# A change to a kernel

A Trainium2 kernel in raw Bass for eight cores. Each change is traced through the code before it is run; then its result is given, and at the end why.

## The inputs

From the reference program:

~~~python
D_MODEL = 1024
BATCH = 8
SEQ = 2048
DEPTH = 1
HEAD_DIM = 64
N_HEADS_A = 8
N_KV_A = 2
N_HEADS_B = 8
N_KV_B = 2
WIDTH_A = N_HEADS_A * HEAD_DIM
WIDTH_B = N_HEADS_B * HEAD_DIM
MIX_WIDTH = WIDTH_A + WIDTH_B
KV_A = N_KV_A * HEAD_DIM
KV_B = N_KV_B * HEAD_DIM
SPLIT_SIZES = (WIDTH_A, KV_A, KV_A, WIDTH_A, WIDTH_B, KV_B, KV_B, WIDTH_B)
IN_COLS = sum(SPLIT_SIZES)
Q_BLOCK = 128
WINDOW = 128
GRID_W = 64
ROPE_THETA = 10000.0
N_BUCKETS = 32
MAX_DISTANCE = 128
EPS = 1e-6
MASK_VALUE = -1e30
def setup_inputs(seed: int = 0) -> dict:
    key = jax.random.key(seed)
    ks = jax.random.split(key, 14)
    f32 = jnp.float32
    x = jax.random.normal(ks[0], (BATCH, SEQ, D_MODEL), f32)
    c = jax.random.normal(ks[1], (BATCH, D_MODEL), f32)
    w_ada = jax.random.normal(ks[2], (DEPTH, D_MODEL, 3 * D_MODEL), f32) * (0.3 * D_MODEL ** -0.5)
    b_ada = jax.random.normal(ks[3], (DEPTH, 3 * D_MODEL), f32) * 0.01
    g_pre = 1.0 + 0.05 * jax.random.normal(ks[4], (DEPTH, D_MODEL), f32)
    g_post = 1.0 + 0.05 * jax.random.normal(ks[5], (DEPTH, D_MODEL), f32)
    w_in = jax.random.normal(ks[6], (DEPTH, D_MODEL, IN_COLS), f32) * D_MODEL ** -0.5
    qn_a = 1.0 + 0.05 * jax.random.normal(ks[7], (DEPTH, HEAD_DIM), f32)
    kn_a = 1.0 + 0.05 * jax.random.normal(ks[8], (DEPTH, HEAD_DIM), f32)
    sink_b = jax.random.normal(ks[9], (DEPTH, N_HEADS_B), f32)
    w_out = jax.random.normal(ks[10], (DEPTH, MIX_WIDTH, D_MODEL), f32) * MIX_WIDTH ** -0.5
    rel_table = jax.random.normal(ks[11], (N_BUCKETS, N_HEADS_B), f32) * 0.5
    return {"x": x, "c": c, "w_ada": w_ada, "b_ada": b_ada, "g_pre": g_pre,
            "g_post": g_post, "w_in": w_in, "qn_a": qn_a, "kn_a": kn_a,
            "sink_b": sink_b, "w_out": w_out, "rel_table": rel_table}
~~~

## The kernel

This version passes the check below. Parts that the changes do not touch are left out, as marked.

~~~python
import contextlib
import numpy as np
import concourse.bass as bass
import concourse.mybir as mybir
from concourse.bass_utils import run_bass_kernel_spmd
F32 = mybir.dt.float32
BF16 = mybir.dt.bfloat16
AF = mybir.ActivationFunctionType
ALU = mybir.AluOpType
AX = mybir.AxisListType
S = 2048
D = 1024
NT = 16
KC = 8
EPS = 1e-6
N_CORES = 8
def _t5_bucket(rel):
    nb = 16
    max_exact = 8
    ret = (rel > 0).astype(np.int32) * nb
    n = np.abs(rel)
    nf = np.maximum(n, max_exact).astype(np.float32)
    large = max_exact + (np.log(nf / np.float32(max_exact)) / np.float32(np.log(128 / max_exact)) * np.float32(nb - max_exact)).astype(np.int32)
    large = np.minimum(large, nb - 1)
    return ret + np.where(n < max_exact, n, large)
def _constants():
# ... lines 27 to 34 left out
    rope = np.tile(np.concatenate([cos_a, cos_b, sin_a, sin_b], axis=1), (4, 1)).astype(np.float32)
# ... lines 36 to 46 left out
def build_program():
    nc = bass.Bass("TRN2", target_bir_lowering=False)
    def din(name, shape):
        return nc.dram_tensor(name, list(shape), F32, kind="ExternalInput").ap()
    x_d = din("x", [S, D])
    cT_d = din("cT", [128, 8])
    wada_d = din("w_ada", [D, 3 * D])
    badaT_d = din("b_adaT", [128, 24])
    bgate_d = din("b_gate", [1, D])
    gpreT_d = din("g_preT", [128, 8])
    gpost_d = din("g_post", [1, D])
    win_d = din("w_in", [D, 2560])
    gains_d = din("gains", [128, 4])
    sink_d = din("sink", [1, 8])
    rel_d = din("rel_table", [32, 8])
    wout_d = din("w_out", [D, D])
    rope_d = din("rope", [128, 192])
    onehot_d = din("onehot", [32, 512])
    madd8_d = din("madd8", [8, 512])
    cbf_d = din("cbf", [128, 384])
    out_d = nc.dram_tensor("out", [S, D], F32, kind="ExternalOutput").ap()
    scr_t = nc.dram_tensor("scr", [8, 128, 512], F32, kind="Internal")
    scr_d = scr_t.ap()
    wada_v = wada_d.rearrange("(kc p) n -> p kc n", p=128)
    win_v = win_d.rearrange("(kc p) n -> p kc n", p=128)
    wout_v = wout_d.rearrange("(kc p) n -> p kc n", p=128)
    x_v = x_d.rearrange("(b p) d -> b p d", p=128)
    out_v = out_d.rearrange("(b p) d -> b p d", p=128)
    with contextlib.ExitStack() as stack:
        TOTAL_WORDS = 52880
        big = stack.enter_context(nc.sbuf_tensor("big", [128, TOTAL_WORDS], F32))
        psum = stack.enter_context(nc.psum_tensor("psum", [128, 8, 512], F32))
        def sem(name):
            return stack.enter_context(nc.semaphore(name))
        off = [0]
        def region(words):
            o = off[0]
            off[0] += words
            return o
# ... lines 86 to 98 left out
        assert off[0] <= TOTAL_WORDS
        def f32v(o, n, parts=slice(0, 128)):
            return big[parts, o:o + n]
        def bf16v(o, nwords, parts=slice(0, 128)):
            return big[parts, o:o + nwords].bitcast(BF16)
        hT = bf16v(o_hT, 8192).rearrange("p (k t) -> p k t", k=8)
        GT = bf16v(o_G, 8192).rearrange("p (k t) -> p k t", k=8)
        QKA = bf16v(o_QKA, 5120).rearrange("p (k t) -> p k t", k=5)
        QB = bf16v(o_QB, 4096).rearrange("p (k t) -> p k t", k=4)
        KB = bf16v(o_KB, 1024)
        V = bf16v(o_V, 2048).rearrange("p (b d) -> p b d", b=16)
        BT = f32v(o_BT, 3072).rearrange("p (h j) -> p h j", h=8)
        GG = f32v(o_GG, 1024)
# ... lines 112 to 116 left out
        SLOT_KB, SLOT_QB, SLOT_GB = 7, (8, 9, 10, 11), (0, 1, 2, 3)
        SLOT_GA = (4, 5, 6, 4)
        SLOT_WO = (0, 1, 5, 6, 2, 3, 7, 8)
        sm = [o_SM]
        def small(words):
            o = sm[0]
            sm[0] += words
            return o
# ... lines 125 to 131 left out
        modT = f32v(small(16), 16)
        a1 = f32v(small(8), 8)
        ss1 = f32v(small(16), 16)
        rstd1 = f32v(small(16), 16)
# ... lines 136 to 150 left out
        NXT = len(xt)
# ... lines 152 to 162 left out
        oh = big[0:32, o_BT + 8:o_BT + 520]
        frow = big[0:8, o_BT + 520:o_BT + 1032]
        madd = big[0:8, o_BT + 1032:o_BT + 1544]
        PT = [bf16v(o_A + i * 512, 512).rearrange("p (u q) -> p u q", u=2) for i in range(4)]
        Os = f32v(o_A + 2048, 512)
        Rs = f32v(o_A + 2560, 512)
        etmp = [f32v(o_A + 3072 + i * 512, 512) for i in range(2)]
        s4 = [f32v(o_B + i * 1536, 1536).rearrange("p (h j) -> p h j", h=4) for i in range(2)]
        P4 = [bf16v(o_B + 3072 + i * 768, 768).rearrange("p (h j) -> p h j", h=4) for i in range(2)]
        PTB = [bf16v(o_B + 4608 + i * 1536, 1536).rearrange("p (b q) -> p b q", b=24) for i in range(2)]
        ytile = [f32v(o_QKA + i * 1024, 1024) for i in range(3)]
        xr = [f32v(o_QB + i * 1024, 1024) for i in range(3)]
        junk5 = PT[0]
        def bank(b, parts=slice(0, 128)):
            return psum[parts, b, :]
        def bank_bf(b):
            return psum[:, b, :].bitcast(BF16)
        lo, hi = slice(0, 64), slice(64, 128)
        d_c, d_bada, d_gpre, d_gains, d_rope = sem("d_c"), sem("d_bada"), sem("d_gpre"), sem("d_gains"), sem("d_rope")
        d_rel, d_oh, d_madd, d_sink, d_cbf = sem("d_rel"), sem("d_oh"), sem("d_madd"), sem("d_sink"), sem("d_cbf")
        d_scr, d_bt, d_bgate, d_gpost = sem("d_scr"), sem("d_bt"), sem("d_bgate"), sem("d_gpost")
        d_wada = [sem(f"d_wada{i}") for i in range(4)]
        d_wgate = sem("d_wgate")
        d_xt = [sem(f"d_xt{i}") for i in range(NXT)]
        d_wqk, d_wv = sem("d_wqk"), sem("d_wv")
        d_slot = [sem(f"d_slot{i}") for i in range(12)]
        d_wo = [sem(f"d_wo{i}") for i in range(8)]
        d_shuf = [sem(f"d_shuf{i}") for i in range(12)]
        d_ptb = [sem(f"d_ptb{i}") for i in range(2)]
        d_xr = [sem(f"d_xr{i}") for i in range(3)]
        d_out = [sem(f"d_out{i}") for i in range(3)]
        s_init, s_cexp, s_cact, s_mod, s_a1 = sem("s_init"), sem("s_cexp"), sem("s_cact"), sem("s_mod"), sem("s_a1")
        s_sq1, s_ln1, s_rstd, s_xn, s_T, s_hT = sem("s_sq1"), sem("s_ln1"), sem("s_rstd"), sem("s_xn"), sem("s_T"), sem("s_hT")
        s_rtab, s_brow, s_frow, s_nsink = sem("s_rtab"), sem("s_brow"), sem("s_frow"), sem("s_nsink")
        s_rmm, s_rsq, s_rss, s_rln, s_rrq = sem("s_rmm"), sem("s_rsq"), sem("s_rss"), sem("s_rln"), sem("s_rrq")
        s_rt, s_radd, s_rst = sem("s_rt"), sem("s_radd"), sem("s_rst")
        s_v, s_vev, s_pf, s_pfe = sem("s_v"), sem("s_vev"), sem("s_pf"), sem("s_pfe")
        s_qk, s_exp, s_pv, s_apc, s_ap = sem("s_qk"), sem("s_exp"), sem("s_pv"), sem("s_apc"), sem("s_ap")
        s_f, s_kq, s_tanh, s_gt = sem("s_f"), sem("s_kq"), sem("s_tanh"), sem("s_gt")
        s_g1, s_gr, s_g2, s_gg = sem("s_g1"), sem("s_gr"), sem("s_g2"), sem("s_gg")
        s_bqk, s_ttr, s_bts, s_bex, s_bes = sem("s_bqk"), sem("s_ttr"), sem("s_bts"), sem("s_bex"), sem("s_bes")
        s_bden, s_br, s_bn, s_bpv, s_bo = sem("s_bden"), sem("s_br"), sem("s_bn"), sem("s_bpv"), sem("s_bo")
        s_bp0 = sem("s_bp0")
        s_y, s_ysq, s_yln, s_yrstd, s_yt, s_yadd = sem("s_y"), sem("s_ysq"), sem("s_yln"), sem("s_yrstd"), sem("s_yt"), sem("s_yadd")
        def rope_banks(r):
            return (2, 3) if r % 2 == 0 else (4, 5)
        def n_rt(r):
            return 11 * (r // 3) + (0, 3, 7)[r % 3]
        pre_jobs = [("kb", 0, 0), ("qb", 0, 0), ("qb", 1, 0), ("qb", 2, 0), ("qb", 3, 0), ("kb", 0, 1)]
        itersA = [(hp, qc, kb) for hp in range(4) for qc in range(4) for kb in range(NT)]
        nA = len(itersA)
        def a_banks(i):
            return (0, 1) if i % 2 == 0 else (2, 3)
# ... lines 216 to 226 left out
        for nt in range(1, 4):
# ... lines 228 to 237 left out
        before = {}
# ... lines 239 to 241 left out
        for i, k, a, b in jobs:
            kind = "kq" if k in ("kb", "qb") else "g" if k in ("ga", "gb") else k
            number[(k, a, b)] = count.get(kind, 0)
            count[kind] = count.get(kind, 0) + 1
            if k not in ("bqk", "bpv", "g1", "g2"):
                number[("f", k, a, b)] = count.get("f", 0)
                count["f"] = count.get("f", 0) + 1
            if k == "bqk":
                before[(k, a, b)] = (last_in[6], last_in[7])
                last_in[6] = last_in[7] = (k, a, b)
            else:
                bank_of[(k, a, b)] = 6 + turn
                before[(k, a, b)] = last_in[6 + turn]
                last_in[6 + turn] = (k, a, b)
                turn = 1 - turn
        def keys(n):
            return (1 if n == 0 else 0), (2 if n == NT - 1 else 3)
        def sp_program(e):
            e.dma_start(out=c_sb, in_=cT_d).then_inc(d_c, 16)
            e.dma_start(out=badaT, in_=badaT_d).then_inc(d_bada, 16)
            e.dma_start(out=gpreT, in_=gpreT_d).then_inc(d_gpre, 16)
            for tb in range(4):
                e.dma_start(out=xt[tb], in_=x_v[tb]).then_inc(d_xt[tb], 16)
            e.dma_start(out=ropec, in_=rope_d).then_inc(d_rope, 16)
            e.dma_start(out=gains, in_=gains_d).then_inc(d_gains, 16)
            e.dma_start(out=rel33, in_=rel_d).then_inc(d_rel, 16)
            e.dma_start(out=oh, in_=onehot_d).then_inc(d_oh, 16)
            e.dma_start(out=madd, in_=madd8_d).then_inc(d_madd, 16)
            e.dma_start(out=sinkb, in_=bass.AP(sink_d.tensor, 0, [[0, 128], [1, 8]])).then_inc(d_sink, 16)
            e.wait_ge(d_wada[2], 16)
            for tb in range(4, NXT):
                e.dma_start(out=xt[tb], in_=x_v[tb]).then_inc(d_xt[tb], 16)
            for nt in range(4):
                for tb in range(NXT + 4 * nt, min(NXT + 4 * nt + 4, NT)):
                    e.wait_ge(s_xn, tb - NXT + 1)
                    e.dma_start(out=xt[tb % NXT], in_=x_v[tb]).then_inc(d_xt[tb % NXT], 16)
                for r in range(3 * nt, 3 * nt + 3):
                    sp_shuffle(e, r, nt)
                if nt == 1:
                    e.wait_ge(s_frow, 1)
                    e.dma_start(out=scr_d, in_=frow.unsqueeze(1).broadcast_to([8, 128, 512])).then_inc(d_scr, 16)
                if nt == 2:
                    e.wait_ge(d_scr, 16)
                    e.dma_start(out=BT, in_=bass.AP(scr_t, 127, [[511, 128], [65536, 8], [1, 384]])).then_inc(d_bt, 16)
            e.dma_start(out=GG[0:1, :], in_=gpost_d).then_inc(d_gpost, 16)
            for n in range(NT):
                for hb in range(2):
                    e.wait_ge(s_bn, 2 * n + hb + 1)
                    if n == 0:
                        e.wait_ge(s_bp0, hb + 1)
                    if n >= 2:
                        e.wait_ge(s_bpv, n - 1)
                    e.dma_start_transpose(out=PTB[n % 2][:, 12 * hb:12 * hb + 12, :], in_=P4[hb].rearrange("p h j -> p (h j)")).then_inc(d_ptb[hb], 16)
                if n == 11:
                    e.wait_ge(s_gt, number[("gb", 3, 3)] + 1)
                    e.dma_start(out=grow, in_=bgate_d).then_inc(d_bgate, 16)
            for tb in range(3):
                e.dma_start(out=xr[tb], in_=x_v[tb]).then_inc(d_xr[tb], 16)
            for tb in range(NT):
                e.wait_ge(s_yadd, tb + 1)
                e.dma_start(out=out_v[tb], in_=ytile[tb % 3]).then_inc(d_out[tb % 3], 16)
                if tb + 3 < NT:
                    e.dma_start(out=xr[tb % 3], in_=x_v[tb + 3]).then_inc(d_xr[tb % 3], 16)
            for i in range(3):
                e.wait_ge(d_out[i], 16 * len(range(i, NT, 3)))
        def sp_shuffle(e, r, nt):
            tsl = slice(nt * 512, (nt + 1) * 512)
            st = stage[r % 2]
            e.wait_ge(s_rst, r + 1)
            for q in range(4):
                if r % 3 == 0:
                    d0 = 64 * (q % 2) + 32 * (q // 2)
                    e.dma_start(out=QKA[d0:d0 + 32, 4, tsl], in_=st[32 * q:32 * q + 32, 0, :]).then_inc(d_shuf[r], 16)
                else:
                    for s in range(2):
                        d0 = 64 * (q // 2) + 32 * s
                        e.dma_start(out=QKA[d0:d0 + 32, 2 * (r % 3 - 1) + q % 2, tsl], in_=st[32 * q:32 * q + 32, s, :]).then_inc(d_shuf[r], 16)
        def pool_program(e):
            e.dma_start(out=cbf, in_=cbf_d).then_inc(d_cbf, 16)
            for cb in range(4):
                e.dma_start(out=wab[cb], in_=wada_v[:, :, cb * 512:(cb + 1) * 512]).then_inc(d_wada[cb], 16)
            e.dma_start(out=Wqkv[:, :, 0:640], in_=win_v[:, :, 0:640]).then_inc(d_wqk, 16)
            e.dma_start(out=Wqkv[:, :, 640:896], in_=win_v[:, :, 640:896]).then_inc(d_wv, 16)
# ... lines 325 to 327 left out
            for tab, a0 in ((cosT, 0), (sinT, 96)):
                e.tensor_tensor(out=tab.rearrange("p (r c) -> p r c", r=32), in0=ropec[:, a0:a0 + 32].unsqueeze(2).broadcast_to([128, 32, 64]),
                                in1=ropec[:, a0 + 32:a0 + 96].unsqueeze(1).broadcast_to([128, 32, 64]), op=ALU.mult).then_inc(s_rtab, 1)
            for r in range(12):
                pool_rope(e, r)
# ... lines 333 to 356 left out
        def pool_rope(e, r):
            a, b = t1[r % 2], t2[r % 2]
            e.wait_ge(s_rt, n_rt(r + 1))
            if r >= 1 and r % 3 < 2:
                e.wait_ge(s_radd, 2 * r)
            if r % 3 == 0:
                e.tensor_tensor(out=a[lo, 0, :], in0=a[lo, 0, :], in1=b[lo, 0, :], op=ALU.subtract).then_inc(s_radd, 1)
                e.wait_ge(s_radd, 2 * r + 1)
                e.tensor_tensor(out=a[hi, 0, :], in0=a[hi, 0, :], in1=b[hi, 0, :], op=ALU.add).then_inc(s_radd, 1)
            else:
                e.tensor_tensor(out=a[:, 0, :], in0=a[:, 0, :], in1=b[:, 0, :], op=ALU.subtract).then_inc(s_radd, 1)
                e.tensor_tensor(out=a[:, 1, :], in0=a[:, 1, :], in1=b[:, 1, :], op=ALU.add).then_inc(s_radd, 1)
        def pool_b_norm(e, n, hb):
            c0, c1 = keys(n)
            jsl = slice(128 * c0, 128 * c1)
            i0 = 8 * n + 4 * hb
            e.wait_ge(s_br, 2 * n + hb + 1)
            if n == 0:
                e.memset(P4[hb][:, :, 0:128], 0.0).then_inc(s_bp0, 1)
            if n >= 1:
                e.wait_ge(d_ptb[hb], 16 * n)
            e.tensor_tensor(out=P4[hb][:, :, jsl], in0=s4[hb][:, :, jsl], in1=den[:, i0:i0 + 4].unsqueeze(2).broadcast_to([128, 4, 128 * (c1 - c0)]),
                            op=ALU.mult).then_inc(s_bn, 1)
        def pe_program(e):
            e.wait_ge(d_rel, 16)
            e.wait_ge(d_oh, 16)
            e.matmul(bank(6, slice(0, 8)), rel33, oh, start=True, stop=True).then_inc(s_brow, 1)
            e.wait_ge(d_cbf, 16)
            pe_transpose(e, 0, (0, 1))
            e.wait_ge(s_cact, 4)
            for cb in range(4):
                e.wait_ge(d_wada[cb], 16)
                for j in range(4):
                    fc = cb * 4 + j
                    for kc in range(KC):
                        mm = e.matmul(bank(7)[:, fc:fc + 1], wab[cb][:, kc, j * 128:(j + 1) * 128], cact_bf[:, kc:kc + 1],
                                      start=(kc == 0), stop=(kc == KC - 1))
                mm.then_inc(s_mod, 1)
            pe_transpose(e, 0, (2, 3))
            e.wait_ge(s_frow, 1)
            for nt in range(4):
                r = 3 * nt
                pe_rope_proj(e, r, nt)
                pe_rope_proj(e, r + 1, nt)
                pe_rope_sum(e, r)
                pe_v(e, 2 * nt)
                pe_rope_proj(e, r + 2, nt)
                pe_rope_sum(e, r + 1)
                pe_v(e, 2 * nt + 1)
                if nt < 3:
                    pe_transpose(e, nt + 1, (0, 1))
                    pe_rope_sum(e, r + 2)
                    pe_transpose(e, nt + 1, (2, 3))
                else:
                    pe_pre(e, 0)
                    pe_rope_sum(e, r + 2)
                    for i in range(1, len(pre_jobs)):
                        pe_pre(e, i)
            pe_a_qk(e, 0)
            pe_a_qk(e, 1)
            for i in range(nA):
                if i + 2 < nA:
                    pe_a_qk(e, i + 2)
                pe_a_pv(e, i)
                for k, a, b in aux[i]:
                    if k == "bqk":
                        pe_b_qk(e, a, b)
                    elif k == "bpv":
                        pe_b_pv(e, a)
                    elif k == "g1":
                        pe_gate(e, a)
                    elif k == "g2":
                        pe_gate_bcast(e, a)
                    else:
                        pe_feat(e, k, a, b)
            for ch in range(8):
                e.wait_ge(d_wo[ch], 16)
            for tb in range(NT):
                pe_out(e, tb)
        def pe_transpose(e, nt, fills):
            for f in fills:
                tps = bank_bf(f % 2).rearrange("p (k t) -> p k t", k=2)
                if 4 * nt + f >= 2:
                    e.wait_ge(s_hT, 2 * (4 * nt + f - 1))
                for i in range(4):
                    e.wait_ge(s_xn, 4 * nt + i + 1)
                    for k in range(2):
                        kc = 2 * f + k
                        mm = e.transpose(tps[:, k, i * 128:(i + 1) * 128], xn[i][:, kc * 128:(kc + 1) * 128], ident_bf)
                mm.then_inc(s_T, 1)
        def pe_rope_proj(e, r, nt):
            ba, bb = rope_banks(r)
            tsl = slice(nt * 512, (nt + 1) * 512)
            if r == 0:
                e.wait_ge(d_wqk, 16)
            if r % 3 == 0:
                e.wait_ge(s_hT, 8 * (nt + 1))
            if r >= 2:
                e.wait_ge(s_rt, n_rt(r - 1))
                e.wait_ge(s_rsq, r - 1)
            if r % 3 == 0:
                cols = ((ba, 0),)
            else:
                c0 = 128 + 256 * (r % 3 - 1)
                cols = ((ba, c0), (bb, c0 + 128))
            for b, c0 in cols:
                for kc in range(KC):
                    mm = e.matmul(bank(b), Wqkv[:, kc, c0:c0 + 128], hT[:, kc, tsl], start=(kc == 0), stop=(kc == KC - 1))
            mm.then_inc(s_rmm, 1)
        def pe_rope_sum(e, r):
            e.wait_ge(s_rsq, r + 1)
            if r >= 1:
                e.wait_ge(s_rln, r)
            if r % 3 == 0:
                e.matmul(bank(6), sel_k, sq[r % 2][:, 0, :], start=True, stop=True).then_inc(s_rss, 1)
            else:
                e.matmul(bank(6), sel_q, sq[r % 2][:, 0, :], start=True, stop=False)
                e.matmul(bank(6), sel_q, sq[r % 2][:, 1, :], start=False, stop=True).then_inc(s_rss, 1)
        def pe_v(e, i):
            if i == 0:
                e.wait_ge(d_wv, 16)
                e.wait_ge(s_a1, 1)
            if i >= 1:
                e.wait_ge(s_vev, i)
            for half in range(2):
                tb = 2 * i + half
                for kc in range(KC):
                    mm = e.matmul(bank(7)[:, half * 256:(half + 1) * 256], hT[:, kc, tb * 128:(tb + 1) * 128], Wqkv[:, kc, 640:896],
                                  start=(kc == 0), stop=(kc == KC - 1))
            mm.then_inc(s_v, 1)
        def pe_pre(e, i):
            k, j, nt = pre_jobs[i]
            slot = SLOT_KB if k == "kb" else SLOT_QB[j]
            if nt == 0:
                e.wait_ge(d_slot[slot], 16)
            if i < 2:
                e.wait_ge(s_hT, 32)
            if i >= 2:
                e.wait_ge(s_pfe, i - 1)
            for kc in range(KC):
                mm = e.matmul(bank(i % 2), wslot[slot][:, kc, :], hT[:, kc, nt * 512:(nt + 1) * 512], start=(kc == 0), stop=(kc == KC - 1))
            mm.then_inc(s_pf, 1)
        def pe_a_qk(e, i):
            hp, qc, kb = itersA[i]
            sL, sU = a_banks(i)
            if hp == 0 and qc == 0 and kb % 4 == 0:
                e.wait_ge(d_shuf[3 * (kb // 4)], 64)
            if hp % 2 == 0 and kb == 0:
                e.wait_ge(d_shuf[3 * qc + 1 + hp // 2], 128)
            if i == 0:
                e.wait_ge(s_pfe, 6)
            if i == 1:
                e.wait_ge(s_rt, n_rt(11))
                e.wait_ge(s_rsq, 11)
            if i >= 2:
                e.wait_ge(s_exp, i - 1)
            qsl, ksl = slice(qc * 512, (qc + 1) * 512), slice(kb * 128, (kb + 1) * 128)
            e.matmul(bank(sL), QKA[lo, 4, ksl], QKA[lo, hp, qsl], start=True, stop=True)
            e.matmul(bank(sU), QKA[hi, 4, ksl], QKA[hi, hp, qsl], start=True, stop=True).then_inc(s_qk, 1)
# ... lines 516 to 549 left out
        def pe_feat(e, k, j, nt):
# ... lines 551 to 559 left out
            else:
                slot = SLOT_GA[j]
                if nt == 0:
                    e.wait_ge(d_slot[slot], 32 if j == 3 else 16)
            pe_wait_aux_bank(e, (k, j, nt), b)
            for kc in range(KC):
                mm = e.matmul(bank(b), wslot[slot][:, kc, :], hT[:, kc, nt * 512:(nt + 1) * 512], start=(kc == 0), stop=(kc == KC - 1))
            mm.then_inc(s_f, 1)
        def pe_gate(e, n):
            b = bank_of[("g1", n, 0)]
            e.wait_ge(d_wgate, 16 * (n + 1))
            pe_wait_aux_bank(e, ("g1", n, 0), b)
            for kc in range(KC):
                mm = e.matmul(bank(b, slice(0, 1)), cact_bf[:, kc:kc + 1], wgate[:, kc, :], start=(kc == 0), stop=(kc == KC - 1))
            mm.then_inc(s_g1, 1)
        def pe_gate_bcast(e, n):
            b = bank_of[("g2", n, 0)]
            pe_wait_aux_bank(e, ("g2", n, 0), b)
            e.wait_ge(s_gr, 2 * n + 2)
            e.matmul(bank(b), ones_f[0:1, :], grow[:, n * 512:(n + 1) * 512], start=True, stop=True).then_inc(s_g2, 1)
# ... lines 580 to 595 left out
        def pe_b_pv(e, n):
            b = bank_of[("bpv", n, 0)]
            c0, c1 = keys(n)
            pt = PTB[n % 2].rearrange("p (g u j c) q -> p g u j c q", g=2, u=2, j=2)
            pe_wait_aux_bank(e, ("bpv", n, 0), b)
            for hb in range(2):
                e.wait_ge(d_ptb[hb], 16 * (n + 1))
            for c in range(c0, c1):
                for u, parts in ((0, lo), (1, hi)):
                    mm = e.matmul(bank(b, parts), V[:, n - 1 + c, 128 + 64 * u:192 + 64 * u], pt[:, :, u, :, c, :], start=(c == c0), stop=(c == c1 - 1))
            mm.then_inc(s_bpv, 1)
        def pe_out(e, tb):
            b0 = 0 if tb % 2 == 0 else 2
            if tb % 4 == 0:
                e.wait_ge(s_ap, 6 * (13 + tb // 4))
                e.wait_ge(s_bo, min(tb + 4, NT))
            if tb < 2:
                e.wait_ge(s_exp, nA - 1 + tb)
            if tb >= 2:
                e.wait_ge(s_yt, tb - 1)
            for n in range(2):
                for ch in range(8):
                    mm = e.matmul(bank(b0 + n), GT[:, ch, tb * 128:(tb + 1) * 128], woslot[SLOT_WO[ch]][:, n * 512:(n + 1) * 512],
                                  start=(ch == 0), stop=(ch == 7))
            mm.then_inc(s_y, 1)
        def act_program(e):
            e.wait_ge(d_c, 16)
            e.activation(out=e_sb, in_=c_sb, func=AF.Exp, scale=-1.0).then_inc(s_cexp, 1)
            e.wait_ge(s_init, 6)
            act_x(e, 0)
            for nt in range(4):
                r = 3 * nt
                act_rope_sq(e, r)
                act_rope_sq(e, r + 1)
                act_rope_rq(e, r)
                if nt < 3:
                    act_x(e, nt + 1)
                act_v(e, 2 * nt)
                act_rope_sq(e, r + 2)
                act_rope_rq(e, r + 1)
                act_v(e, 2 * nt + 1)
                act_rope_rq(e, r + 2)
            for i in range(len(pre_jobs)):
                act_pre(e, i)
            for i in range(nA + 4):
                if i < nA:
                    act_a_exp(e, i)
                if 2 <= i < nA + 2:
                    for k, a, b in aux[i - 2]:
                        if k in ("ga", "gb"):
                            act_tanh(e, k, a, b)
                if 3 <= i < nA + 3:
                    for k, a, b in aux[i - 3]:
                        if k == "bqk":
                            act_b_exp(e, a, b)
            for tb in range(NT):
                b0 = 0 if tb % 2 == 0 else 2
                yps = psum[:, b0:b0 + 2, :]
                e.wait_ge(s_y, tb + 1)
                e.activation(out=junk5, in_=yps, func=AF.Square, accum_out=ss5[:, tb:tb + 1]).then_inc(s_ysq, 1)
                e.wait_ge(s_ysq, tb + 1)
                e.activation(out=rstd5[:, tb:tb + 1], in_=ss5[:, tb:tb + 1], func=AF.Ln, scale=1.0 / D, bias=4 * EPS).then_inc(s_yln, 1)
                e.wait_ge(s_yln, tb + 1)
                e.activation(out=rstd5[:, tb:tb + 1], in_=rstd5[:, tb:tb + 1], func=AF.Exp, scale=-0.5).then_inc(s_yrstd, 1)
        def act_x(e, nt):
            for tb in range(4 * nt, 4 * nt + 4):
                e.wait_ge(d_xt[tb % NXT], 16 * (tb // NXT + 1))
                if tb >= 1:
                    e.wait_ge(s_sq1, tb)
                e.activation(out=junk, in_=xt[tb % NXT], func=AF.Square, accum_out=ss1[:, tb:tb + 1]).then_inc(s_sq1, 1)
            bsl = slice(4 * nt, 4 * nt + 4)
            e.wait_ge(s_sq1, 4 * nt + 4)
            e.activation(out=rstd1[:, bsl], in_=ss1[:, bsl], func=AF.Ln, scale=1.0 / D, bias=EPS).then_inc(s_ln1, 1)
            e.wait_ge(s_ln1, nt + 1)
            e.activation(out=rstd1[:, bsl], in_=rstd1[:, bsl], func=AF.Exp, scale=-0.5).then_inc(s_rstd, 1)
        def act_rope_sq(e, r):
            ba, bb = rope_banks(r)
            e.wait_ge(s_rmm, r + 1)
            if r >= 2:
                e.wait_ge(s_rss, r - 1)
            if r % 3 == 0:
                e.activation(out=sq[r % 2][:, 0, :], in_=bank(ba), func=AF.Square).then_inc(s_rsq, 1)
            else:
                e.activation(out=sq[r % 2], in_=psum[:, ba:ba + 2, :], func=AF.Square).then_inc(s_rsq, 1)
        def act_rope_rq(e, r):
            e.wait_ge(s_rss, r + 1)
            if r >= 2:
                e.wait_ge(s_rst, r - 1)
            e.activation(out=rq[r % 2], in_=bank(6), func=AF.Ln, scale=1.0 / 64, bias=EPS).then_inc(s_rln, 1)
            e.wait_ge(s_rln, r + 1)
            e.activation(out=rq[r % 2], in_=rq[r % 2], func=AF.Exp, scale=-0.5).then_inc(s_rrq, 1)
        def act_v(e, i):
            e.wait_ge(s_v, i + 1)
            e.activation(out=V[:, 2 * i:2 * i + 2, :], in_=bank(7).rearrange("p (b d) -> p b d", b=2), func=AF.Copy).then_inc(s_vev, 1)
        def act_pre(e, i):
            k, j, nt = pre_jobs[i]
            tsl = slice(nt * 512, (nt + 1) * 512)
            e.wait_ge(s_pf, i + 1)
            if i == 0:
                e.wait_ge(s_xn, NT)
            e.activation(out=KB[:, tsl] if k == "kb" else QB[:, j, tsl], in_=bank(i % 2), func=AF.Copy).then_inc(s_pfe, 1)
        def act_a_exp(e, i):
            sL, sU = a_banks(i)
            e.wait_ge(s_qk, i + 1)
            if i == 0:
                e.wait_ge(s_rt, n_rt(12))
            if i >= 4:
                e.wait_ge(s_pv, i - 3)
            e.activation(out=PT[i % 4], in_=psum[:, sL:sL + 2, :], func=AF.Exp, scale=0.125).then_inc(s_exp, 1)
        def act_tanh(e, k, j, nt):
            m = number[(k, j, nt)]
            e.wait_ge(s_f, number[("f", k, j, nt)] + 1)
            if m >= 2:
                e.wait_ge(s_gt, m - 1)
            e.activation(out=etmp[m % 2], in_=bank(bank_of[(k, j, nt)]), func=AF.Tanh, scale=0.5).then_inc(s_tanh, 1)
        def act_b_exp(e, n, j):
            hb, jj = j // 2, j % 2
# ... lines 713 to 720 left out
            if jj == 1:
                e.wait_ge(s_bts, 2 * n + hb + 1)
                e.activation(out=es[:, i0:i0 + 4], in_=es[:, i0:i0 + 4], func=AF.Exp).then_inc(s_bes, 1)
        def dve_program(e):
            e.memset(ones_bf, 1.0).then_inc(s_init, 1)
            e.memset(ones_f, 1.0).then_inc(s_init, 1)
            e.memset(ss1, 0.0).then_inc(s_init, 1)
            e.memset(ss5, 0.0).then_inc(s_init, 1)
            e.memset(den, 0.0).then_inc(s_init, 1)
            e.memset(nm, 0.0).then_inc(s_init, 1)
            e.wait_ge(s_cexp, 1)
            e.tensor_scalar(out=e_sb, in0=e_sb, scalar1=1.0, scalar2=1.0, op0=ALU.add, op1=ALU.mult).then_inc(s_cact, 1)
            e.wait_ge(s_cact, 1)
            e.reciprocal(out=e_sb, in_=e_sb).then_inc(s_cact, 1)
            e.wait_ge(s_cact, 2)
            e.tensor_tensor(out=cact_f, in0=c_sb, in1=e_sb, op=ALU.mult).then_inc(s_cact, 1)
            e.wait_ge(s_cact, 3)
            e.tensor_copy(out=cact_bf, in_=cact_f).then_inc(s_cact, 1)
            dve_xn(e, 0)
            e.wait_ge(d_sink, 16)
            e.tensor_scalar(out=nsink, in0=sinkb, scalar1=-1.0, scalar2=1.0, op0=ALU.mult, op1=ALU.mult).then_inc(s_nsink, 1)
            e.wait_ge(s_brow, 1)
            e.wait_ge(d_madd, 16)
            e.scalar_tensor_tensor(out=frow, in0=bank(6, slice(0, 8)), scalar=8.0, in1=madd, op0=ALU.mult, op1=ALU.add).then_inc(s_frow, 1)
            e.wait_ge(s_mod, 4)
            e.wait_ge(d_bada, 16)
            e.wait_ge(d_gpre, 16)
            e.tensor_tensor(out=modT, in0=bank(7)[:, 0:16], in1=badaT[:, 0:16], op=ALU.add).then_inc(s_a1, 1)
            e.wait_ge(s_a1, 1)
            e.scalar_tensor_tensor(out=a1, in0=modT[:, 8:16], scalar=1.0, in1=gpreT, op0=ALU.add, op1=ALU.mult).then_inc(s_a1, 1)
            e.wait_ge(s_a1, 2)
            e.wait_ge(d_gains, 16)
            dve_hT(e, 0)
            for nt in range(4):
                r = 3 * nt
                dve_rope_t(e, r, nt)
                dve_rope_t(e, r + 1, nt)
                dve_rope_out(e, r)
                if nt < 3:
                    dve_xn(e, nt + 1)
                dve_rope_t(e, r + 2, nt)
                dve_rope_out(e, r + 1)
                if nt < 3:
                    dve_hT(e, nt + 1)
                dve_rope_out(e, r + 2)
            e.wait_ge(s_rst, 12)
            e.wait_ge(d_shuf[10], 128)
            e.wait_ge(d_shuf[11], 128)
            e.wait_ge(d_bt, 16)
            e.wait_ge(s_nsink, 1)
            for i in range(nA + 6):
                g, kb = i // NT, i % NT
                if i < nA and kb == NT - 1:
                    dve_a_copy(e, g)
                if i < nA:
                    for k, a, b in aux[i]:
                        if k == "bqk":
                            dve_b_scores(e, a, b)
                        elif k == "bpv":
# ... lines 780 to 784 left out
                        elif k in ("kb", "qb"):
                            dve_kq(e, k, a, b)
                        else:
                            dve_gt(e, k, a, b)
                if g >= 1 and kb < 4:
# ... lines 790 to 792 left out
                if 5 <= i < nA + 5:
                    for k, a, b in aux[i - 5]:
                        if k == "bqk" and b % 2 == 1:
                            dve_b_den(e, a, b // 2)
            for tb in range(NT):
                b0 = 0 if tb % 2 == 0 else 2
                yi = tb % 3
                e.wait_ge(s_yrstd, tb + 1)
                if tb >= 3:
                    e.wait_ge(d_out[yi], 16 * (tb // 3))
                e.scalar_tensor_tensor(out=ytile[yi].rearrange("p (u q) -> p u q", u=2), in0=psum[:, b0:b0 + 2, :], scalar=rstd5[:, tb:tb + 1],
                                       in1=GG.rearrange("p (u q) -> p u q", u=2), op0=ALU.mult, op1=ALU.mult).then_inc(s_yt, 1)
                e.wait_ge(s_yt, tb + 1)
                e.wait_ge(d_xr[yi], 16 * (tb // 3 + 1))
                e.tensor_tensor(out=ytile[yi], in0=ytile[yi], in1=xr[yi], op=ALU.add).then_inc(s_yadd, 1)
        def dve_xn(e, nt):
            e.wait_ge(s_rstd, nt + 1)
            if nt >= 1:
                e.wait_ge(s_T, 4 * nt)
            for i in range(4):
                tb = 4 * nt + i
                e.tensor_scalar_mul(out=xn[i], in0=xt[tb % NXT], scalar1=rstd1[:, tb:tb + 1]).then_inc(s_xn, 1)
        def dve_hT(e, nt):
            for kc in range(KC):
                if kc % 2 == 0:
                    e.wait_ge(s_T, 4 * nt + kc // 2 + 1)
                src = bank_bf((kc // 2) % 2).rearrange("p (k t) -> p k t", k=2)
                e.tensor_scalar(out=hT[:, kc, nt * 512:(nt + 1) * 512], in0=src[:, kc % 2, :], scalar1=a1[:, kc:kc + 1], scalar2=modT[:, kc:kc + 1],
                                op0=ALU.mult, op1=ALU.add).then_inc(s_hT, 1)
        def dve_rope_t(e, r, nt):
            ba, bb = rope_banks(r)
            tsl = slice(nt * 512, (nt + 1) * 512)
            a, b = t1[r % 2], t2[r % 2]
            e.wait_ge(s_rsq, r + 1)
            if r == 0:
                e.wait_ge(s_rtab, 2)
            if r >= 2:
                e.wait_ge(s_rst, r - 1)
            if r % 3 == 0:
                g = gains[:, 2:3]
                e.scalar_tensor_tensor(out=a[:, 0, :], in0=bank(ba), scalar=g, in1=cosT[:, tsl], op0=ALU.mult, op1=ALU.mult).then_inc(s_rt, 1)
                e.scalar_tensor_tensor(out=b[lo, 0, :], in0=bank(ba, hi), scalar=g[hi], in1=sinT[hi, tsl], op0=ALU.mult, op1=ALU.mult).then_inc(s_rt, 1)
                e.scalar_tensor_tensor(out=b[hi, 0, :], in0=bank(ba, lo), scalar=g[lo], in1=sinT[lo, tsl], op0=ALU.mult, op1=ALU.mult).then_inc(s_rt, 1)
            else:
                gf, gs = gains[:, 0:1], gains[:, 1:2]
                e.scalar_tensor_tensor(out=a[:, 0, :], in0=bank(ba), scalar=gf, in1=cosT[:, tsl], op0=ALU.mult, op1=ALU.mult).then_inc(s_rt, 1)
                e.scalar_tensor_tensor(out=b[:, 0, :], in0=bank(bb), scalar=gs, in1=sinT[:, tsl], op0=ALU.mult, op1=ALU.mult).then_inc(s_rt, 1)
                e.scalar_tensor_tensor(out=a[:, 1, :], in0=bank(bb), scalar=gs, in1=cosT[:, tsl], op0=ALU.mult, op1=ALU.mult).then_inc(s_rt, 1)
                e.scalar_tensor_tensor(out=b[:, 1, :], in0=bank(ba), scalar=gf, in1=sinT[:, tsl], op0=ALU.mult, op1=ALU.mult).then_inc(s_rt, 1)
        def dve_rope_out(e, r):
            e.wait_ge(s_radd, 2 * r + 2)
            e.wait_ge(s_rrq, r + 1)
            if r >= 2:
                e.wait_ge(d_shuf[r - 2], 64 if (r - 2) % 3 == 0 else 128)
            if r % 3 == 0:
                e.tensor_tensor(out=stage[r % 2][:, 0, :], in0=t1[r % 2][:, 0, :], in1=rq[r % 2], op=ALU.mult).then_inc(s_rst, 1)
            else:
                e.tensor_tensor(out=stage[r % 2], in0=t1[r % 2], in1=rq[r % 2].unsqueeze(1).broadcast_to([128, 2, 512]), op=ALU.mult).then_inc(s_rst, 1)
        def dve_a_copy(e, g):
            e.wait_ge(s_pv, NT * (g + 1))
            if g >= 1:
                e.wait_ge(s_ap, 6 * g)
            e.tensor_copy(out=Rs, in_=bank(OB2)).then_inc(s_apc, 1)
            e.tensor_copy(out=Os, in_=bank(OB1)).then_inc(s_apc, 1)
        def dve_a_recip(e, g, k):
            qsl = slice(128 * k, 128 * k + 128)
            if k == 0:
                e.wait_ge(s_apc, 2 * g + 2)
            e.reciprocal(out=Rs[:, qsl], in_=Rs[:, qsl]).then_inc(s_ap, 1)
        def dve_a_post(e, g):
            hp, qc = g // 4, g % 4
            qsl = slice(qc * 512, (qc + 1) * 512)
            e.wait_ge(s_ap, 6 * g + 4)
            e.wait_ge(s_gt, number[("ga", hp, qc)] + 1)
            e.tensor_tensor(out=Rs, in0=Rs, in1=GT[:, hp, qsl], op=ALU.mult).then_inc(s_ap, 1)
            e.wait_ge(s_ap, 6 * g + 5)
            e.tensor_tensor(out=GT[:, hp, qsl], in0=Os, in1=Rs, op=ALU.mult).then_inc(s_ap, 1)
        def dve_kq(e, k, j, nt):
            tsl = slice(nt * 512, (nt + 1) * 512)
            e.wait_ge(s_f, number[("f", k, j, nt)] + 1)
            e.tensor_copy(out=KB[:, tsl] if k == "kb" else QB[:, j, tsl], in_=bank(bank_of[(k, j, nt)])).then_inc(s_kq, 1)
        def dve_gt(e, k, j, nt):
            m = number[(k, j, nt)]
            ch = j if k == "ga" else 4 + j
            e.wait_ge(s_tanh, m + 1)
            e.scalar_tensor_tensor(out=GT[:, ch, nt * 512:(nt + 1) * 512], in0=etmp[m % 2], scalar=1.0, in1=bank(bank_of[(k, j, nt)]),
                                   op0=ALU.add, op1=ALU.mult).then_inc(s_gt, 1)
        def dve_gate_row(e, n):
            nsl = slice(n * 512, (n + 1) * 512)
            e.wait_ge(d_bgate, 16)
            e.wait_ge(d_gpost, 16)
            e.wait_ge(s_g1, n + 1)
            e.tensor_tensor(out=grow[:, nsl], in0=bank(bank_of[("g1", n, 0)], slice(0, 1)), in1=grow[:, nsl], op=ALU.add).then_inc(s_gr, 1)
            e.wait_ge(s_gr, 2 * n + 1)
            e.tensor_tensor(out=grow[:, nsl], in0=grow[:, nsl], in1=GG[0:1, nsl], op=ALU.mult).then_inc(s_gr, 1)
        def dve_gate_copy(e, n):
            e.wait_ge(s_g2, n + 1)
            e.tensor_copy(out=GG[:, n * 512:(n + 1) * 512], in_=bank(bank_of[("g2", n, 0)])).then_inc(s_gg, 1)
        def dve_b_scores(e, n, j):
# ... lines 892 to 897 left out
            for u in range(2):
                h = 2 * u + jj
                col = 4 * hb + h
                e.tensor_tensor_reduce(out=s4[hb][:, h, jsl], in0=bank(6 + u)[:, 0:128 * (c1 - c0)], in1=BT[:, col, jsl], scale=-0.125,
                                       scalar=nsink[:, col:col + 1], op0=ALU.add, op1=ALU.min, accum_out=nm[:, 8 * n + col:8 * n + col + 1]).then_inc(s_ttr, 1)
            if jj == 1:
                i0 = 8 * n + 4 * hb
                e.wait_ge(s_ttr, 2 * (4 * n + j) + 2)
                e.tensor_tensor(out=es[:, i0:i0 + 4], in0=nm[:, i0:i0 + 4], in1=sinkb[:, 4 * hb:4 * hb + 4], op=ALU.add).then_inc(s_bts, 1)
        def dve_b_den(e, n, hb):
            i0 = 8 * n + 4 * hb
            k = 2 * n + hb
            e.wait_ge(s_bex, 4 * k + 4)
            e.wait_ge(s_bes, k + 1)
            e.tensor_tensor(out=den[:, i0:i0 + 4], in0=den[:, i0:i0 + 4], in1=es[:, i0:i0 + 4], op=ALU.add).then_inc(s_bden, 1)
            e.wait_ge(s_bden, k + 1)
            e.reciprocal(out=den[:, i0:i0 + 4], in_=den[:, i0:i0 + 4]).then_inc(s_br, 1)
        def dve_b_out(e, n):
            nsl = slice(128 * n, 128 * (n + 1))
            e.wait_ge(s_bpv, n + 1)
            if n % 4 == 0:
                e.wait_ge(s_gt, number[("gb", 3, n // 4)] + 1)
            e.tensor_tensor(out=GT[:, 4:8, nsl], in0=bank(bank_of[("bpv", n, 0)]).rearrange("p (j q) -> p j q", j=4), in1=GT[:, 4:8, nsl],
                            op=ALU.mult).then_inc(s_bo, 1)
        with nc.Block() as block:
            @block.sync
            def _(e):
                sp_program(e)
            @block.gpsimd
            def _(e):
                pool_program(e)
            @block.tensor
            def _(e):
                pe_program(e)
            @block.scalar
            def _(e):
                act_program(e)
            @block.vector
            def _(e):
                dve_program(e)
    mybir.codegen_inst_isa_subclasses(nc)
    return nc
def _host_inputs(x, c, w_ada, b_ada, g_pre, g_post, w_in, qn_a, kn_a, sink_b, w_out, rel_table):
# ... lines 941 to 968 left out
    gains[:, 0] = np.tile(qn[first], 4)
    gains[:, 1] = np.tile(qn[second], 4)
# ... lines 971 to 993 left out
_NC_CACHE = {}
def kernel(x, c, w_ada, b_ada, g_pre, g_post, w_in, qn_a, kn_a, sink_b, w_out, rel_table):
    in_maps = _host_inputs(x, c, w_ada, b_ada, g_pre, g_post, w_in, qn_a, kn_a, sink_b, w_out, rel_table)
    if "nc" not in _NC_CACHE:
        _NC_CACHE["nc"] = build_program()
    nc = _NC_CACHE["nc"]
    res = run_bass_kernel_spmd(nc, in_maps, core_ids=list(range(N_CORES)))
    out = np.stack([np.asarray(r["out"], np.float32) for r in res.results], axis=0)
    return out
~~~

## The check

Each version is built for the chip and then run in the instruction-level simulator with its race detector on. The run must end, and the outputs must be finite and agree with the reference within bounds. A version can fail by a data race, a semaphore race, a deadlock, NaN or inf, wrong values, a read of memory that it has not written, or a refusal by the build. The simulator fills memory that was never written with NaN and refuses most reads of bytes that still belong to an earlier tile.

## Change 1, to the kernel above

~~~diff
--- before.py
+++ after.py
@@ -65,6 +65,7 @@
     madd8_d = din("madd8", [8, 512])
     cbf_d = din("cbf", [128, 384])
     out_d = nc.dram_tensor("out", [S, D], F32, kind="ExternalOutput").ap()
+    row_t = nc.dram_tensor("row", [8, 512], F32, kind="Internal")
     scr_t = nc.dram_tensor("scr", [8, 128, 512], F32, kind="Internal")
     scr_d = scr_t.ap()
     wada_v = wada_d.rearrange("(kc p) n -> p kc n", p=128)
@@ -180,7 +181,7 @@
         lo, hi = slice(0, 64), slice(64, 128)
         d_c, d_bada, d_gpre, d_gains, d_rope = sem("d_c"), sem("d_bada"), sem("d_gpre"), sem("d_gains"), sem("d_rope")
         d_rel, d_oh, d_madd, d_sink, d_cbf = sem("d_rel"), sem("d_oh"), sem("d_madd"), sem("d_sink"), sem("d_cbf")
-        d_scr, d_bt, d_bgate, d_gpost = sem("d_scr"), sem("d_bt"), sem("d_bgate"), sem("d_gpost")
+        d_row, d_scr, d_bt, d_bgate, d_gpost = sem("d_row"), sem("d_scr"), sem("d_bt"), sem("d_bgate"), sem("d_gpost")
         d_wada = [sem(f"d_wada{i}") for i in range(4)]
         d_wgate = sem("d_wgate")
         d_xt = [sem(f"d_xt{i}") for i in range(NXT)]
@@ -268,19 +269,21 @@
             e.dma_start(out=oh, in_=onehot_d).then_inc(d_oh, 16)
             e.dma_start(out=madd, in_=madd8_d).then_inc(d_madd, 16)
             e.dma_start(out=sinkb, in_=bass.AP(sink_d.tensor, 0, [[0, 128], [1, 8]])).then_inc(d_sink, 16)
-            e.wait_ge(d_wada[2], 16)
+            e.wait_ge(d_wada[1], 16)
+            e.wait_ge(s_frow, 1)
+            e.dma_start(out=row_t.ap(), in_=frow).then_inc(d_row, 16)
             for tb in range(4, NXT):
                 e.dma_start(out=xt[tb], in_=x_v[tb]).then_inc(d_xt[tb], 16)
+            e.wait_ge(d_row, 16)
             for nt in range(4):
-                for tb in range(NXT + 4 * nt, min(NXT + 4 * nt + 4, NT)):
+                for tb in (range(NXT, 11), range(11, 15), range(15, 16), ())[nt]:
                     e.wait_ge(s_xn, tb - NXT + 1)
                     e.dma_start(out=xt[tb % NXT], in_=x_v[tb]).then_inc(d_xt[tb % NXT], 16)
                 for r in range(3 * nt, 3 * nt + 3):
                     sp_shuffle(e, r, nt)
-                if nt == 1:
-                    e.wait_ge(s_frow, 1)
-                    e.dma_start(out=scr_d, in_=frow.unsqueeze(1).broadcast_to([8, 128, 512])).then_inc(d_scr, 16)
                 if nt == 2:
+                    e.dma_start(out=scr_d, in_=bass.AP(row_t, 0, [[512, 8], [0, 128], [1, 512]])).then_inc(d_scr, 16)
+                if nt == 3:
                     e.wait_ge(d_scr, 16)
                     e.dma_start(out=BT, in_=bass.AP(scr_t, 127, [[511, 128], [65536, 8], [1, 384]])).then_inc(d_bt, 16)
             e.dma_start(out=GG[0:1, :], in_=gpost_d).then_inc(d_gpost, 16)
@@ -397,21 +400,21 @@
             for nt in range(4):
                 r = 3 * nt
                 pe_rope_proj(e, r, nt)
+                if nt < 3:
+                    pe_transpose(e, nt + 1, (0, 1))
                 pe_rope_proj(e, r + 1, nt)
                 pe_rope_sum(e, r)
-                pe_v(e, 2 * nt)
+                if nt < 3:
+                    pe_transpose(e, nt + 1, (2, 3))
                 pe_rope_proj(e, r + 2, nt)
                 pe_rope_sum(e, r + 1)
+                pe_v(e, 2 * nt)
                 pe_v(e, 2 * nt + 1)
-                if nt < 3:
-                    pe_transpose(e, nt + 1, (0, 1))
-                    pe_rope_sum(e, r + 2)
-                    pe_transpose(e, nt + 1, (2, 3))
-                else:
+                if nt == 3:
                     pe_pre(e, 0)
-                    pe_rope_sum(e, r + 2)
-                    for i in range(1, len(pre_jobs)):
-                        pe_pre(e, i)
+                pe_rope_sum(e, r + 2)
+            for i in range(1, len(pre_jobs)):
+                pe_pre(e, i)
             pe_a_qk(e, 0)
             pe_a_qk(e, 1)
             for i in range(nA):
@@ -622,17 +625,20 @@
             e.wait_ge(d_c, 16)
             e.activation(out=e_sb, in_=c_sb, func=AF.Exp, scale=-1.0).then_inc(s_cexp, 1)
             e.wait_ge(s_init, 6)
-            act_x(e, 0)
+            act_x(e, 0, (0, 1, 2, 3))
+            act_x(e, 1, (0, 1, 2, 3))
             for nt in range(4):
                 r = 3 * nt
                 act_rope_sq(e, r)
                 act_rope_sq(e, r + 1)
                 act_rope_rq(e, r)
-                if nt < 3:
-                    act_x(e, nt + 1)
-                act_v(e, 2 * nt)
+                if nt < 2:
+                    act_x(e, nt + 2, (0, 1))
                 act_rope_sq(e, r + 2)
                 act_rope_rq(e, r + 1)
+                act_v(e, 2 * nt)
+                if nt < 2:
+                    act_x(e, nt + 2, (2, 3))
                 act_v(e, 2 * nt + 1)
                 act_rope_rq(e, r + 2)
             for i in range(len(pre_jobs)):
@@ -657,17 +663,19 @@
                 e.activation(out=rstd5[:, tb:tb + 1], in_=ss5[:, tb:tb + 1], func=AF.Ln, scale=1.0 / D, bias=4 * EPS).then_inc(s_yln, 1)
                 e.wait_ge(s_yln, tb + 1)
                 e.activation(out=rstd5[:, tb:tb + 1], in_=rstd5[:, tb:tb + 1], func=AF.Exp, scale=-0.5).then_inc(s_yrstd, 1)
-        def act_x(e, nt):
-            for tb in range(4 * nt, 4 * nt + 4):
+        def act_x(e, nt, tiles):
+            for i in tiles:
+                tb = 4 * nt + i
                 e.wait_ge(d_xt[tb % NXT], 16 * (tb // NXT + 1))
                 if tb >= 1:
                     e.wait_ge(s_sq1, tb)
                 e.activation(out=junk, in_=xt[tb % NXT], func=AF.Square, accum_out=ss1[:, tb:tb + 1]).then_inc(s_sq1, 1)
-            bsl = slice(4 * nt, 4 * nt + 4)
-            e.wait_ge(s_sq1, 4 * nt + 4)
-            e.activation(out=rstd1[:, bsl], in_=ss1[:, bsl], func=AF.Ln, scale=1.0 / D, bias=EPS).then_inc(s_ln1, 1)
-            e.wait_ge(s_ln1, nt + 1)
-            e.activation(out=rstd1[:, bsl], in_=rstd1[:, bsl], func=AF.Exp, scale=-0.5).then_inc(s_rstd, 1)
+            if tiles[-1] == 3:
+                bsl = slice(4 * nt, 4 * nt + 4)
+                e.wait_ge(s_sq1, 4 * nt + 4)
+                e.activation(out=rstd1[:, bsl], in_=ss1[:, bsl], func=AF.Ln, scale=1.0 / D, bias=EPS).then_inc(s_ln1, 1)
+                e.wait_ge(s_ln1, nt + 1)
+                e.activation(out=rstd1[:, bsl], in_=rstd1[:, bsl], func=AF.Exp, scale=-0.5).then_inc(s_rstd, 1)
         def act_rope_sq(e, r):
             ba, bb = rope_banks(r)
             e.wait_ge(s_rmm, r + 1)
@@ -750,18 +758,21 @@
             e.scalar_tensor_tensor(out=a1, in0=modT[:, 8:16], scalar=1.0, in1=gpreT, op0=ALU.add, op1=ALU.mult).then_inc(s_a1, 1)
             e.wait_ge(s_a1, 2)
             e.wait_ge(d_gains, 16)
-            dve_hT(e, 0)
+            dve_hT(e, 0, (0, 1, 2, 3))
+            dve_xn(e, 1)
             for nt in range(4):
                 r = 3 * nt
                 dve_rope_t(e, r, nt)
+                if nt < 3:
+                    dve_hT(e, nt + 1, (0, 1))
                 dve_rope_t(e, r + 1, nt)
+                if nt < 3:
+                    dve_hT(e, nt + 1, (2, 3))
                 dve_rope_out(e, r)
-                if nt < 3:
-                    dve_xn(e, nt + 1)
                 dve_rope_t(e, r + 2, nt)
                 dve_rope_out(e, r + 1)
-                if nt < 3:
-                    dve_hT(e, nt + 1)
+                if nt < 2:
+                    dve_xn(e, nt + 2)
                 dve_rope_out(e, r + 2)
             e.wait_ge(s_rst, 12)
             e.wait_ge(d_shuf[10], 128)
@@ -812,13 +823,14 @@
             for i in range(4):
                 tb = 4 * nt + i
                 e.tensor_scalar_mul(out=xn[i], in0=xt[tb % NXT], scalar1=rstd1[:, tb:tb + 1]).then_inc(s_xn, 1)
-        def dve_hT(e, nt):
-            for kc in range(KC):
-                if kc % 2 == 0:
-                    e.wait_ge(s_T, 4 * nt + kc // 2 + 1)
-                src = bank_bf((kc // 2) % 2).rearrange("p (k t) -> p k t", k=2)
-                e.tensor_scalar(out=hT[:, kc, nt * 512:(nt + 1) * 512], in0=src[:, kc % 2, :], scalar1=a1[:, kc:kc + 1], scalar2=modT[:, kc:kc + 1],
-                                op0=ALU.mult, op1=ALU.add).then_inc(s_hT, 1)
+        def dve_hT(e, nt, fills):
+            for f in fills:
+                src = bank_bf(f % 2).rearrange("p (k t) -> p k t", k=2)
+                e.wait_ge(s_T, 4 * nt + f + 1)
+                for k in range(2):
+                    kc = 2 * f + k
+                    e.tensor_scalar(out=hT[:, kc, nt * 512:(nt + 1) * 512], in0=src[:, k, :], scalar1=a1[:, kc:kc + 1], scalar2=modT[:, kc:kc + 1],
+                                    op0=ALU.mult, op1=ALU.add).then_inc(s_hT, 1)
         def dve_rope_t(e, r, nt):
             ba, bb = rope_banks(r)
             tsl = slice(nt * 512, (nt + 1) * 512)
~~~

### Trace

**Step 1. The diff, hunk by hunk.**
- New DRAM tensor `row_t`, [8, 512] F32, Internal.
- New semaphore `d_row`.
- `sp_program`: waits on `d_wada[1]` instead of `d_wada[2]`, then on `s_frow`. It copies `frow` to `row_t` (`d_row`) and loads `xt` 4..NXT-1. Reloads are regrouped as `(range(NXT, 11), range(11, 15), range(15, 16), ())[nt]`. `scr` is filled from `row_t` at nt 2, and `BT` is loaded at nt 3.
- `pe_program`: transposes of nt+1 (banks 0, 1) move between the rope projections (banks 2 to 5); both `pe_v` (bank 7) come after the second rope sum (bank 6). `pe_pre` 1..5 leaves the loop.
- `act_program`: `act_x(e, 1, ...)` moves ahead of the loop; `act_x(e, nt + 2, (0, 1))` and `(2, 3)` sit inside it for nt < 2.
- `act_x`: takes `tiles`; the Ln/Exp pair runs only if `tiles[-1] == 3`.
- `dve_program`: `dve_xn(e, 1)` before the loop, `dve_hT` halves between `dve_rope_t` calls, `dve_xn(e, nt + 2)` after `dve_rope_out(e, r + 1)`.
- `dve_hT`: takes `fills`.

**Step 2. The row and scratch path.** Does `row_t` hold data before it is read? `frow` is written by DVE with `.then_inc(s_frow, 1)`, and SP has `e.wait_ge(s_frow, 1)` before the row DMA. SP then does `e.wait_ge(d_row, 16)` before the loop, so the nt 2 read of `row_t` follows a landed write. The DMA page of the Trainium skill requires exactly this full completion wait, since a shared queue does not order a read after an earlier DMA's write. The source pattern `[[512, 8], [0, 128], [1, 512]]` has shape 8 x 128 x 512, like `scr_d`; only the source repeats. The `BT` load overwrites `frow`, `oh` and `madd`; by then `d_row` and `d_scr` have been awaited and `s_frow` covers the PE and DVE reads. This path is ordered.

**Step 3. Can the early `s_frow` wait stall?** `frow` needs `s_brow` (PE's first matmul, on `rel33` and `oh`) and `d_madd`, all loaded earlier on SP. DVE reaches it after `dve_xn(e, 0)`, which needs `act_x` of tiles 0..3, also loaded earlier. No cycle exists here.

**Step 4. Transpose banks and `xn`.** Fill F = 4·nt + f uses bank f % 2 and waits for `s_hT` 2·(F-1). For F = 4 that is 6, meaning fills 0..2 are evacuated, which frees bank 0; for F = 5 it is 8. For the last, F = 15, it is 28, so fill 13 is out of bank 1. `dve_xn(e, 1)` waits `s_T` 4, so the transposes of group 0 have finished with `xn`. DVE's `dve_hT(e, nt + 1, (0, 1))` waits for `s_T` 4(nt+1)+1 and +2, in the order PE produces them. These counts agree.

**Step 5. Rope banks and V.** `pe_rope_proj(e, 2, 0)` waits for `n_rt(1)` = 3 and `s_rsq` 1; DVE issues `dve_rope_t(e, 0, 0)` before anything that depends on that projection. Bank 6 is rewritten only after `s_rln`, and bank 7 only after `s_vev`. ACT does `act_v(e, 0)` after `act_rope_rq(e, 1)`, matching PE's `pe_v(e, 0)` after `pe_rope_sum(e, 1)`. These moved calls do not by themselves form a cycle.

**Step 6. Who loads the tiles that the earlier `act_x` reads?** NXT is set in left-out lines (`xt` itself), so the question is traced without assuming it.

At nt = 0, ACT calls `act_x(e, 2, (0, 1))`, tiles 8 and 9, then `act_x(e, 2, (2, 3))`, tiles 10 and 11. Only afterwards come `act_v(e, 1)` and `act_rope_rq(e, 2)`. Tile 11 waits `d_xt[11 % NXT]` at `16 * (11 // NXT + 1)`, which includes tile 11's own load.

On SP, at nt = 0 the reload list is `range(NXT, 11)`, ending at tile 10. For NXT at most 11, tile 11 first appears in `range(11, 15)`, at nt = 1. Between them stand `sp_shuffle(e, 0, 0)`, `sp_shuffle(e, 1, 0)` and `sp_shuffle(e, 2, 0)`; the last has `e.wait_ge(s_rst, 3)`.

**Step 7. Can `s_rst` reach 3 without tile 11?** Its increments stand in `dve_rope_out`, one per r. The third is `dve_rope_out(e, 2)`, which waits `s_rrq` 3. ACT's `act_rope_rq(e, 2)` gives that value, but ACT is held in `act_x(e, 2, (2, 3))` on tile 11. DVE is held even sooner: before `dve_rope_out(e, 2)` it runs `dve_xn(e, 2)`, waiting `s_rstd` 3, which ACT gives after tile 11's Square.

The ring is therefore SP shuffle 2 → DVE `dve_rope_out(e, 2)` → ACT `act_x` tile 11 → SP load of tile 11, behind shuffle 2. Each engine's stream waits in program order, so no timing escapes it.

**Step 8. Does a larger NXT escape?** For NXT of 12 to 15, tile 11 is loaded up front. Tile 15 is then the test: SP issues it at nt = 2, from `range(15, 16)`, after `sp_shuffle(e, 5, 1)` with `s_rst` 6. ACT needs tile 15 in `act_x(e, 3, (2, 3))` at nt = 1, before `act_rope_rq(e, 5)`, and DVE's `dve_xn(e, 3)` precedes `dve_rope_out(e, 5)`. The same ring closes. Only sixteen buffers would avoid it, and then the whole reload scheme with `tb % NXT` and its `s_xn` waits would be empty.

**Step 9. Why the old order did not have this ring.** Formerly `act_x(e, 2)` ran at nt = 1, after `act_rope_rq(e, 2)`, and `dve_xn(e, 2)` ran after `dve_rope_out(e, 2)`. So shuffle 2 could complete before tile 11 was requested. The change moves both consumers one group earlier, while tile 11 stays behind the group-0 shuffles.

**Step 10. Remaining places.** `pe_pre` 1..5 after the loop keeps its `s_pfe` waits, and bank 0 and 1 use after `s_hT` 32 is unchanged. The left-out pool lines show no printed role in loading `xt`.

**Step 11. Weighing.** Row staging, transposes and rope banks are ordered. The load ring of steps 6 to 8 is met in the first group on every schedule, for any plausible NXT. The forecast is a deadlock: SP at `s_rst` 3, ACT at tile 11, DVE at `s_rstd` 3, with PE and Pool stopping behind them.

Verdict before the run: it deadlocks (chance of passing: 4 in 100).

### Result

The version deadlocked.

~~~text
DeadlockException: Deadlock detected!
simulate(): machine quiescent with 5 timeline(s) still parked — deadlock:
  Core 0: DVE waits for ACT, ACT waits for SP, SP waits for DVE.
  Core 0: DVE is stuck at I-5983 (EventSemaphore, just before kernel.py:825): s_rstd (Sem176) is 2 and must be >= 3. ACT I-4565 (Activation, kernel.py:678) would add 1, but comes 6 instructions after I-4559, where ACT is stuck; 1 more instruction would add to it.
  Core 0: ACT is stuck at I-4559 (EventSemaphore, just before kernel.py:672): d_xt4 (Sem124) is 16 and must be >= 32. SP I-98 (DMACopy, kernel.py:281) would add 16, but comes 10 instructions after I-88, where SP is stuck.
  Core 0: SP is stuck at I-88 (EventSemaphore, just before kernel.py:321): s_rst (Sem191) is 2 and must be >= 3. DVE I-5992 (TensorTensor, kernel.py:862) would add 1, but comes 9 instructions after I-5983, where DVE is stuck; 9 more instructions would add to it.
  Core 0: PL is stuck at I-355 (EventSemaphore, just before kernel.py:366): s_rt (Sem189) is 11 and must be >= 14. DVE I-5995 (TensorScalarPtr, kernel.py:845) would add 1, but comes 12 instructions after I-5983, where DVE is stuck; 32 more instructions would add to it.
  Core 0: PE is stuck at I-854 (EventSemaphore, just before kernel.py:448): s_xn (Sem177) is 8 and must be >= 9. DVE I-5985 (TensorScalarPtr, kernel.py:825) would add 1, but comes 2 instructions after I-5983, where DVE is stuck; 7 more instructions would add to it.
~~~

## Trying a fix

Steps 6 and 7 found this ring. `d_xt4` at 16 of 32 is tile 11's load, so `NXT` is 7; SP holds it behind `s_rst` 3, and DVE needs `s_rstd` 3. Tile 15, behind shuffle 5, closes step 8's ring again. Both move one group earlier in the reload tuple.

~~~diff
--- before.py
+++ after.py
@@ -277,5 +277,5 @@
             e.wait_ge(d_row, 16)
             for nt in range(4):
-                for tb in (range(NXT, 11), range(11, 15), range(15, 16), ())[nt]:
+                for tb in (range(NXT, 12), range(12, 16), (), ())[nt]:
                     e.wait_ge(s_xn, tb - NXT + 1)
                     e.dma_start(out=xt[tb % NXT], in_=x_v[tb]).then_inc(d_xt[tb % NXT], 16)
~~~

Tile 11 now waits only for `s_xn` 5, given by `dve_xn(e, 1)` before DVE's loop. Tile 15 waits for `s_xn` 9, given by `dve_xn(e, 2)`, which precedes the `dve_rope_out(e, 2)` that shuffle 2 already awaited. Each still reloads its buffer after its last reader. No new ring appears when the later groups are walked. The remaining risk is a hidden fault in groups 1 to 3 or in left-out aliases, never reached by the first run. Chance of passing: 90 in 100.

The patched version passed the check.

The run confirms that no ring is left and that the later groups, which the first run did not finish, pass as well; nothing ran on a chip. The try's "never reached" is too strong for group 1: the first message has PE at the `s_xn` 9 wait of `pe_transpose(e, 2, (0, 1))`, after `pe_rope_proj(e, 3, 1)`, and Pool at the `s_rt` 14 wait of `pool_rope(e, 3)`. The patch cures the fault and keeps the change apart from its reload tuple. It adds no hold to the shuffles: `s_rst` 1 already follows `dve_xn(e, 1)`, and `s_rst` 3 already follows `dve_xn(e, 2)`. Tile 15's ring was mended unseen, since no run tested its move alone.

## Why change 1 failed

The deciding rule comes from the code: each stream meets its waits in program order, so a load behind a wait that depends on it never issues. Before the change, ACT and DVE came to each tile only after they had given what the shuffles ahead of its load wait for. A chip would hang too: the Trainium skill's page on hangs lists unsatisfiable semaphore waits as a cause.

The trace in hindsight. The forecast of a deadlock was right, and steps 6 and 7 decided it.

Step 1 is false in "Reloads are regrouped": with `NXT` at 7 the old loop gave the same ranges, 7 to 10, 11 to 14, 15 and none. The change moved the consumers and left these groups as they were.

Step 5 is false in "Bank 6 is rewritten only after `s_rln`, and bank 7 only after `s_vev`": `pe_rope_sum(e, 0)` follows `s_frow` 1, and `pe_v(e, 0)` waits for `s_a1` 1.

Step 8 is false in "the whole reload scheme ... would be empty": with sixteen buffers the literal `range(11, 15)` and `range(15, 16)` still hold five loads.

Step 11's "first group on every schedule, for any plausible NXT" contradicts step 8, whose ring for NXT 12 to 15 closes at nt = 1.

`NXT = len(xt)` is printed, but `xt` is built on left-out lines, so steps 6 and 8 took its value by cases. The message settles it. The run of the patched version showed no second fault.

To carry over. When a consumer such as `act_x` or `dve_xn` is moved a group earlier, find the load of its last tile in the issuing engine's stream, and check that no wait ahead of that load needs something the consumer's engines produce only afterwards.
